# A change to a kernel

A Trainium2 kernel in Tile. Each change is traced through the code before it is run; then its result is given, and at the end why.

## The inputs

From the reference program:

~~~python
D_MODEL = 2048
BATCH = 1
SEQ = 256
DEPTH = 2
HEAD_DIM = 64
MIX_WIDTH = D_MODEL
RW_WIDTH = MIX_WIDTH // 2
AT_WIDTH = MIX_WIDTH - RW_WIDTH
RW_HEADS = RW_WIDTH // HEAD_DIM
AT_HEADS = AT_WIDTH // HEAD_DIM
GQA_GROUP = 4
AT_KV_HEADS = AT_HEADS // GQA_GROUP
KV_WIDTH = AT_KV_HEADS * HEAD_DIM
DECAY_RANK = max(32, int(round(1.8 * D_MODEL ** 0.5 / 32)) * 32)
ICLR_RANK = DECAY_RANK
WINDOW = 128
BLOCK = 128
ROPE_THETA = 10000.0
NORM_EPS = 1e-6
LNX_EPS = 64e-5
RW_SHIFT_WIDTH = 3 * RW_WIDTH + DECAY_RANK + ICLR_RANK
IN_COLS = RW_SHIFT_WIDTH + RW_WIDTH + AT_WIDTH + 2 * KV_WIDTH + AT_WIDTH
kernel_name = "hybrid_rwkv7_swa_sink_encoder"
_drawn_inputs = setup_inputs
def setup_inputs(seed: int = 0) -> dict:
    key = jax.random.key(seed)
    ks = jax.random.split(key, 18)
    f32 = jnp.float32
    nrm = lambda k, shape, s: jax.random.normal(k, shape, f32) * s
    x = nrm(ks[0], (BATCH, SEQ, D_MODEL), 1.0)
    positions = (jnp.arange(SEQ, dtype=jnp.int32)[None, :]
                 + jax.random.randint(ks[1], (BATCH, 1), 0, 1024, dtype=jnp.int32))
    norm_g = 1.0 + nrm(ks[2], (DEPTH, D_MODEL), 0.02)
    w_in = nrm(ks[3], (DEPTH, D_MODEL, IN_COLS), D_MODEL ** -0.5)
    shift_mu = jax.random.uniform(ks[4], (DEPTH, 2, RW_SHIFT_WIDTH), f32, 0.0, 0.5)
    profile = jnp.tile(-6.5 + 5.0 * jnp.linspace(0.0, 1.0, HEAD_DIM, dtype=f32) ** 0.85, RW_HEADS)
    w0 = profile + nrm(ks[5], (DEPTH, 2, RW_WIDTH), 0.1)
    decay_up = nrm(ks[6], (DEPTH, 2, DECAY_RANK, RW_WIDTH), 0.5 * DECAY_RANK ** -0.5)
    a0 = nrm(ks[7], (DEPTH, 2, RW_WIDTH), 0.1)
    iclr_up = nrm(ks[8], (DEPTH, 2, ICLR_RANK, RW_WIDTH), 0.5 * ICLR_RANK ** -0.5)
    k_k = 0.85 + nrm(ks[9], (DEPTH, RW_WIDTH), 0.02)
    k_a = 1.0 + nrm(ks[10], (DEPTH, RW_WIDTH), 0.02)
    r_k = nrm(ks[11], (DEPTH, RW_HEADS, HEAD_DIM), 0.1)
    lnx_g = 1.0 + nrm(ks[12], (DEPTH, RW_WIDTH), 0.02)
    lnx_b = nrm(ks[13], (DEPTH, RW_WIDTH), 0.02)
    sink = nrm(ks[14], (DEPTH, AT_HEADS), 0.5)
    w_out = nrm(ks[15], (DEPTH, MIX_WIDTH, D_MODEL), MIX_WIDTH ** -0.5)
    final_g = 1.0 + nrm(ks[16], (D_MODEL,), 0.02)
    return {"x": x, "positions": positions, "norm_g": norm_g, "w_in": w_in, "shift_mu": shift_mu,
            "w0": w0, "decay_up": decay_up, "a0": a0, "iclr_up": iclr_up, "k_k": k_k, "k_a": k_a,
            "r_k": r_k, "lnx_g": lnx_g, "lnx_b": lnx_b, "sink": sink, "w_out": w_out,
            "final_g": final_g}
def setup_inputs(seed=0):
    import zlib
    import numpy as np
    out = dict(_drawn_inputs(seed))
    spreads = {}
    factors = {'decay_up': 4.253,
     'k_k': 5.065,
     'k_a': 4.067,
     'lnx_g': 4.904,
     'lnx_b': 4.629,
     'sink': 8.0,
     'final_g': 2.905}
    for name, (base, spread) in spreads.items():
        noise = np.random.default_rng([zlib.crc32(name.encode()), seed]).standard_normal(out[name].shape)
        drawn = base * np.exp(spread * noise) if base else spread * noise
        out[name] = jnp.asarray(drawn.astype(out[name].dtype))
    for name, factor in factors.items():
        out[name] = (out[name] * factor).astype(out[name].dtype)
    return out
~~~

## The kernel

This version passes the check below. Parts that the changes do not touch are left out, as marked.

~~~python
from contextlib import ExitStack
import numpy as np
import concourse.bass as bass
import concourse.tile as tile
from concourse import mybir
from concourse._compat import with_exitstack
F32 = mybir.dt.float32
F32R = mybir.dt.float32r
F16 = mybir.dt.float16
U8 = mybir.dt.uint8
I32 = mybir.dt.int32
AF = mybir.ActivationFunctionType
ALU = mybir.AluOpType
AX = mybir.AxisListType
PSUM = bass.MemoryType.PSUM
D = 2048
T = 256
DEPTH = 2
RW = 1024
NKT = D // 128
NP = 8
RANK = 96
NORM_EPS = 1e-6
LNX_EPS = 64e-5
CHUNK = 64
NC = T // CHUNK
DECAY_C = -0.5 * float(np.exp(-0.5))
NEG = -1e30
P_NG, P_MU0, P_MU1, P_KK, P_KA, P_RK, P_LG, P_LB, P_A0 = 0, 16, 42, 68, 76, 84, 92, 100, 108
P_N = 124
NSH = 26
def _layout():
    names = ["ident", "ones", "bones", "bones2", "cen", "trif", "trib", "gmf", "gmb"]
    off = {n: 128 * i for i, n in enumerate(names)}
    n = 128 * len(names)
    off["band"] = n
    n += 512
    off["inv"] = n
    off["sgn"] = n + 1
    n += 2
    off["lvl"] = n
    n += 64 * len(LEVELS)
    off["eye"] = n
    return off, n + 64
MAGIC = 12582912.0
PI_IN = 3.1415925
def split_const(v, bits, n):
    parts = []
    rest = float(v)
    for i in range(n):
        q = 2.0 ** (int(np.floor(np.log2(abs(rest)))) - bits + 1)
        p = np.round(rest / q) * q if i < n - 1 else float(np.float32(rest))
        parts.append(float(p))
        rest -= p
    return parts
LEVELS = [1, 2, 4, 8, 16, 32]
C_OFF, C_N = _layout()
C_KEEP = C_OFF["lvl"]
# ... lines 59 to 95 left out
def hybrid_trunk_kernel(ctx, tc, xT, wi, wv, wo, par, fing, dup, iup, sink, pos, cst, out):
    nc = tc.nc
    V, A, G, PE, SY = nc.vector, nc.scalar, nc.gpsimd, nc.tensor, nc.sync
    def pool(name, bufs, **kw):
        return ctx.enter_context(tc.tile_pool(name=name, bufs=bufs, **kw))
    ctx.enter_context(tc.manual_schedule(engines={mybir.EngineType.PE}))
    cp = pool("cp", 1)
    wrp = pool("wrp", 3)
    wsp = pool("wsp", 2)
    sp = pool("sp", 1)
    big = pool("big", 4)
    dram = pool("dram", 1, space=bass.MemoryType.DRAM)
    ps_main = pool("ps_main", 3, space=PSUM)
    ps_c = pool("ps_c", 1, space=PSUM)
    ps_w = pool("ps_w", 3, space=PSUM)
    def wbank(name):
        return ps_w.tile([128, 512], F32, tag="w", name=name)
    def st(tag, shape, dt=F32, bufs=1):
        return sp.tile([128, *shape], dt, tag=tag, name=tag, bufs=bufs)
    half = (slice(0, 64), slice(64, 128))
    NL = len(LEVELS)
    PR = cp.tile([128, DEPTH, P_N], F32, name="PR")
    C = cp.tile([128, C_KEEP], F32, name="C")
    cc = lambda n, w=128: C[:, C_OFF[n] : C_OFF[n] + w]
    ident, ones, bones, bones2, cen = (cc(n) for n in ("ident", "ones", "bones", "bones2", "cen"))
# ... lines 121 to 123 left out
    def bigt(dt, name):
        return big.tile([128, NKT, T], dt, tag="big", name=name)
    def x_square(ACC, x, k):
        if k == 0:
            A.activation(ACC, x, AF.Square)
        else:
            sq = st("mf", [T])
            A.activation(sq, x, AF.Square)
            V.tensor_tensor(ACC, ACC, sq, op=ALU.add)
    def x_split(XH, XL, x, k, l):
        g = PR[:, l, P_NG + k : P_NG + k + 1]
        A.activation(XH[:, k, :], x, AF.Copy, scale=g)
        V.scalar_tensor_tensor(XL[:, k, :], x, g, XH[:, k, :].bitcast(F32), op0=ALU.mult, op1=ALU.subtract)
    def rms(ACC):
        pr = wbank("pr")
        for b in range(2):
            PE.matmul(pr[:, b : b + 1], ACC[:, b * 128 : (b + 1) * 128], ones[:, 0:1], start=True, stop=True)
        rt = st("rt", [2])
        V.tensor_scalar(rt, pr[:, 0:2], 1.0 / D, NORM_EPS, op0=ALU.mult, op1=ALU.add)
        G.tensor_tensor(rt, rt, mhalf[:, 0:2], op=ALU.pow)
        dg = st("dg", [2, 128])
        pb = wbank("pb")
        for b in range(2):
            V.tensor_scalar(dg[:, b, :], ident, rt[:, b : b + 1], None, op0=ALU.mult)
            PE.matmul(pb[:, b * 128 : (b + 1) * 128], ones, dg[:, b, :], start=True, stop=True)
        rb = st("rb", [T])
        A.activation(rb, pb[:, 0:T], AF.Copy)
        return rt, rb
    def wload(src):
        raw = wrp.tile([128, 1024], F32, tag="raw", name="raw")
        SY.dma_start(out=raw, in_=src)
        return raw
    def wsplit(raw):
        hi = wsp.tile([128, 1024], F32R, tag="hi", name="hi")
        lo = wsp.tile([128, 1024], F32R, tag="lo", name="lo")
        A.activation(hi, raw, AF.Copy)
        V.tensor_tensor(lo, raw, hi.bitcast(F32), op=ALU.subtract)
        return hi, lo
    def halves(src, first=None):
        return [lambda: wsplit(first if first is not None else wload(src[0])), lambda: wsplit(wload(src[1]))]
    class Stream:
        def __init__(self):
            self.q = []
            self.ready = None
        def add(self, load, steps, done=None):
            self.q.append((load, steps, done))
        def left(self):
            return sum(len(x[1]) for x in self.q)
        def run(self, n=None):
            n = self.left() if n is None else n
            while n > 0 and self.q:
                load, steps, done = self.q[0]
                w = self.ready if self.ready is not None else load()
                self.ready = None
                if not isinstance(w, list):
                    w = [w]
                if len(w) == 1:
                    w.append(self.q[1][0]() if len(self.q) > 1 else None)
                while steps and n > 0:
                    steps.pop(0)(w[0])
                    n -= 1
                if steps:
                    self.ready = w
                else:
                    self.q.pop(0)
                    self.ready = w[1]
                    if done:
                        done()
    S = Stream()
    def gemm(src, rh, rl, evac, first=None, begin=None):
        box = []
        def step(kk):
            def f(w):
                if not box:
                    box.append(ps_main.tile([128, T], F32, tag="m", name="pm"))
                    if begin:
                        begin()
                pm = box[0]
                k = kk % 8
                wh, wl = w[0][:, k * 128 : (k + 1) * 128], w[1][:, k * 128 : (k + 1) * 128]
                PE.matmul(pm, wh, rh[:, kk, :], start=(kk == 0), stop=False)
                PE.matmul(pm, wh, rl[:, kk, :], start=False, stop=False)
                PE.matmul(pm, wl, rh[:, kk, :], start=False, stop=(kk == 15))
            return f
        ld = halves(src, first)
        S.add(ld[0], [step(k) for k in range(8)])
        S.add(ld[1], [step(k) for k in range(8, 16)], lambda: evac(box[0]))
    first_w = wload(wi[0, 0, 0])
    XH, XL = bigt(F32R, "XH"), bigt(F32R, "XL")
    ACC = st("acc", [T])
    SY.dma_start(out=PR, in_=par.rearrange("l p n -> p l n"))
    xs = []
    for k in range(NKT):
        x = st("x", [T], bufs=3)
        SY.dma_start(out=x, in_=xT[:, k, :])
        x_split(XH, XL, x, k, 0)
        x_square(ACC, x, k)
    SY.dma_start(out=C, in_=cst[:, 0:C_KEEP])
    mhalf = cp.tile([128, 4], F32, name="mhalf")
    V.memset(mhalf, -0.5)
    DP = cp.tile([128, DEPTH, NSH + 8 + 8 + 16], F32, name="DP")
    LV = cp.tile([128, NL, 512], U8, name="LV")
    EYE = cp.tile([128, 64], F16, name="EYE")
    FG = cp.tile([128, NKT], F32, name="FG")
    SK = cp.tile([128, DEPTH * 16], F32, name="SK")
    COS = cp.tile([128, T], F32, name="COS")
    SIN = cp.tile([128, T], F32, name="SIN")
    def setup():
        posi = st("t1", [T], I32, bufs=3)
        SY.dma_start(out=posi, in_=pos.to_broadcast([128, T]))
        SY.dma_start(out=FG, in_=fing)
        SY.dma_start(out=SK, in_=sink.to_broadcast([128, DEPTH * 16]))
        cin = st("mv", [C_N - C_KEEP], bufs=2)
        SY.dma_start(out=cin, in_=cst[:, C_KEEP:C_N])
        for l in range(DEPTH):
            s = DP[:, l, 0:NSH]
            V.tensor_tensor(s, PR[:, l, P_MU0 : P_MU0 + NSH], PR[:, l, P_MU1 : P_MU1 + NSH], op=ALU.add)
            V.tensor_scalar(s, s, -1.0, 1.0, op0=ALU.mult, op1=ALU.add)
            h = DP[:, l, NSH : NSH + 8]
            V.tensor_scalar(h, PR[:, l, P_KA : P_KA + 8], 0.5, None, op0=ALU.mult)
            V.tensor_scalar(DP[:, l, NSH + 8 : NSH + 16], h, -1.0, 1.0, op0=ALU.mult, op1=ALU.add)
            V.tensor_scalar(DP[:, l, NSH + 16 : NSH + 32], PR[:, l, P_A0 : P_A0 + 16], 0.5, None, op0=ALU.mult)
        V.tensor_scalar(SK, SK, 8.0, None, op0=ALU.mult)
        yield
        ang = st("g", [T], bufs=2)
        nn = st("g", [T], bufs=2)
        V.tensor_copy(ang, posi)
        V.tensor_scalar(ang, ang, C[:, C_OFF["inv"] : C_OFF["inv"] + 1], None, op0=ALU.mult)
        def reduce_by(dst, src, period, bits, shift):
            V.tensor_scalar(nn, src, 1.0 / period, shift, op0=ALU.mult, op1=ALU.add)
            V.tensor_scalar(nn, nn, MAGIC, MAGIC, op0=ALU.add, op1=ALU.subtract)
            cur = src
            for p in split_const(period, bits, 4):
                V.scalar_tensor_tensor(dst, nn, -p, cur, op0=ALU.mult, op1=ALU.add)
                cur = dst
        two_pi = 2.0 * np.pi
        reduce_by(ang, ang, two_pi * 4096.0, 7, 0.0)
        for dst, shift, add in ((SIN, 0.0, 0.0), (COS, 0.25, np.pi / 2)):
            reduce_by(dst, ang, two_pi, 11, shift)
            if add:
                V.tensor_scalar(dst, dst, float(add), None, op0=ALU.add)
            V.tensor_scalar(dst, dst, PI_IN, -PI_IN, op0=ALU.min, op1=ALU.max)
            A.activation(dst, dst, AF.Sin)
        V.tensor_scalar(SIN, SIN, C[:, C_OFF["sgn"] : C_OFF["sgn"] + 1], None, op0=ALU.mult)
        yield
        V.tensor_copy(
            LV.rearrange("p l (n x) -> p l n x", x=32),
            cin[:, 0 : 64 * NL].rearrange("p (l s x) -> p l s x", s=2, x=32)[:, :, 0, :].unsqueeze(2).to_broadcast([128, NL, 16, 32]),
        )
        V.tensor_copy(
            LV.rearrange("p l (n x) -> p l n x", x=32)[:, :, 8:16, :],
            cin[:, 0 : 64 * NL].rearrange("p (l s x) -> p l s x", s=2, x=32)[:, :, 1, :].unsqueeze(2).to_broadcast([128, NL, 8, 32]),
        )
        V.tensor_copy(EYE, cin[:, 64 * NL : 64 * NL + 64])
        yield
    def window(n, *gens):
        gens = [[iter(g), m, 0] for g, m in gens]
        groups = max([m for _, m, _ in gens], default=1)
        done = 0
        for i in range(groups):
            for e in gens:
                while e[2] * groups < (i + 1) * e[1]:
                    next(e[0], None)
                    e[2] += 1
            upto = n * (i + 1) // groups
            S.run(upto - done)
            done = upto
        for e in gens:
            for _ in e[0]:
                pass
    xin = xT
    for l in range(DEPTH):
        prm = lambda o, j: PR[:, l, o + j : o + j + 1]
        dpm = lambda o, j: DP[:, l, o + j : o + j + 1]
        rt, rb = rms(ACC)
        MH, ML = bigt(F32R, "MH"), bigt(F32R, "ML")
        ct = [0]
        def inproj(evac, first=None):
            s = wi[l, ct[0]]
            ct[0] += 1
            gemm(s, XH, XL, evac, first)
        def shift_evac(j, dst):
            def evac(pm):
                u = st("u", [T], bufs=2)
                V.tensor_tensor(u, pm, rb, op=ALU.mult)
                A.activation(dst, u, AF.Identity, scale=dpm(0, j))
                V.scalar_tensor_tensor(dst[:, 1:T], u[:, 0 : T - 1], prm(P_MU0, j), dst[:, 1:T], op0=ALU.mult, op1=ALU.add)
                V.scalar_tensor_tensor(dst[:, 0 : T - 1], u[:, 1:T], prm(P_MU1, j), dst[:, 0 : T - 1], op0=ALU.mult, op1=ALU.add)
            return evac
        def silu_evac(dst):
            def evac(pm):
                g = st("g", [T], bufs=2)
                th = st("g", [T], bufs=2)
                V.tensor_tensor(g, pm, rb, op=ALU.mult)
                A.activation(th, g, AF.Tanh, scale=0.5)
                V.scalar_tensor_tensor(dst, th, 1.0, g, op0=ALU.add, op1=ALU.mult)
            return evac
        def mix_split(j, y, g2):
            mf = st("mf", [T])
            V.scalar_tensor_tensor(mf, y, 0.5, g2, op0=ALU.mult, op1=ALU.mult)
            A.activation(MH[:, j, :], mf, AF.Copy)
            V.tensor_tensor(ML[:, j, :], mf, MH[:, j, :].bitcast(F32), op=ALU.subtract)
        TW = st("TW", [T])
        XA = st("XA", [T])
        xw = st("r", [T], bufs=3)
        def xw_evac(pm):
            shift_evac(24, xw)(pm)
            A.activation(TW[0:RANK, :], xw[0:RANK, :], AF.Tanh)
            V.memset(TW[RANK : RANK + 1, :], 1.0)
        inproj(xw_evac, first_w if l == 0 else None)
        inproj(shift_evac(25, XA))
        def pair_gemms(p, t):
            for n, b in (("k", 2), ("v", 3), ("r", 3), ("gr", 3)):
                t[n] = st(n, [T], bufs=b)
            iu = t["iu"] = st("iu", [2, 128], bufs=2)
            SY.dma_start(out=iu[0:RANK], in_=iup[l, :, :, p * 128 : (p + 1) * 128].rearrange("d r c -> r d c"))
            du = t["du"] = st("du", [2, 128], bufs=2)
            SY.dma_start(out=du[0 : RANK + 1], in_=dup[l, :, :, p * 128 : (p + 1) * 128].rearrange("d r c -> r d c"))
            inproj(shift_evac(p, t["k"]))
            inproj(shift_evac(8 + p, t["v"]))
            inproj(shift_evac(16 + p, t["r"]))
            inproj(silu_evac(t["gr"]))
        def scan_a(p, t):
            K, VV, R, iu, du = t["k"], t["v"], t["r"], t["iu"], t["du"]
            dd = lambda x: x.rearrange("p (d x) -> p d x", d=2)
            two = lambda x: x.unsqueeze(1).to_broadcast([128, 2, T])
            c8 = lambda x: x.rearrange("p (n j) -> p n j", j=64)
            pz = wbank("pz")
            for d in range(2):
                for b in range(2):
                    PE.matmul(pz[:, (2 * d + b) * 128 : (2 * d + b + 1) * 128], TW[0 : RANK + 1, b * 128 : (b + 1) * 128], du[0 : RANK + 1, d, :], start=True, stop=True)
            LW = st("lw", [2, 2, 128])
            lwf = LW.rearrange("p d b x -> p (d b x)")
            A.activation(lwf, pz, AF.Tanh, scale=0.5)
            V.tensor_scalar(lwf, lwf, 1.0, None, op0=ALU.add)
            pa = wbank("pa")
            for d in range(2):
                PE.matmul(pa[:, d * T : (d + 1) * T], iu[0:RANK, d, :], XA[0:RANK, :], start=True, stop=True)
            TH = st("th", [2 * T])
            for d in range(2):
                A.activation(TH[:, d * T : (d + 1) * T], pa[:, d * T : (d + 1) * T], AF.Tanh, scale=0.5, bias=dpm(NSH + 16, d * 8 + p))
            sq = st("t1", [T], bufs=3)
            A.activation(sq, K, AF.Square, scale=prm(P_KK, p))
            KR = st("kr", [T])
            A.activation(KR, K, AF.Identity, scale=prm(P_KK, p))
            yield
            pk = wbank("pk")
            PE.matmul(pk[:, 0:T], bones2, sq, start=True, stop=True)
            pl = wbank("pl")
            for d in range(2):
                for b in range(2):
                    PE.matmul(pl[:, d * 256 + b * 128 : d * 256 + (b + 1) * 128], LW[:, d, b, :], tri[d], start=True, stop=True)
            PP = st("pp", [2, NC, 64])
            IP = st("ip", [2, NC, 64])
            A.activation(PP.rearrange("p d c j -> p (d c j)"), pl, AF.Exp)
            A.activation(IP.rearrange("p d c j -> p (d c j)"), pl, AF.Exp, scale=-1.0)
            KD = st("kd", [T])
            V.reciprocal(KD, pk[:, 0:T])
            V.scalar_tensor_tensor(KD, KD, 0.5e24, KR, op0=ALU.min, op1=ALU.mult)
            yield
            MV = st("mv", [2, NC, 2, 64], bufs=2)
            BK = st("bk", [2, NC, 3, 64])
            km = st("km", [2 * T])
            kr4 = KR.rearrange("p (c j) -> p c j", j=64)
            V.scalar_tensor_tensor(MV[:, 0, :, 0, 1:64], PP[:, 0, :, 0:63], -1.0, kr4[:, :, 1:64], op0=ALU.mult, op1=ALU.mult)
            V.scalar_tensor_tensor(MV[:, 1, :, 0, 0:63], PP[:, 1, :, 1:64], -1.0, kr4[:, :, 0:63], op0=ALU.mult, op1=ALU.mult)
            A.activation(MV[:, 0, :, 0, 0:1], kr4[:, :, 0:1], AF.Copy, scale=-1.0)
            A.activation(MV[:, 1, :, 0, 63:64], kr4[:, :, 63:64], AF.Copy, scale=-1.0)
            A.activation(km, TH, AF.Identity, scale=dpm(NSH, p), bias=dpm(NSH + 8, p))
            V.scalar_tensor_tensor(dd(TH), dd(TH), 1.0, two(KD), op0=ALU.add, op1=ALU.mult)
            BK8 = BK.rearrange("p d c s j -> p (d c) s j")
            IP8 = IP.rearrange("p d c j -> p (d c) j")
            V.tensor_tensor(BK8[:, :, 1, :], c8(TH), IP8, op=ALU.mult)
            V.tensor_tensor(dd(km), dd(km), two(K), op=ALU.mult)
            V.tensor_tensor(BK8[:, :, 2, :], c8(km), IP8, op=ALU.mult)
            A.activation(BK8[64:128, :, 0, :], BK8[64:128, :, 2, :], AF.Copy)
            V.tensor_tensor(
                MV[:, :, :, 1, :], R.rearrange("p (c j) -> p c j", j=64).unsqueeze(1).to_broadcast([128, 2, NC, 64]), PP, op=ALU.mult
            )
            PC = st("pc", [2, NC], bufs=2)
            A.activation(PC[:, 0, :], PP[:, 0, :, 63], AF.Copy)
            A.activation(PC[:, 1, :], PP[:, 1, :, 0], AF.Copy)
            yield
            GE = [st(f"ge{h}", [2, NC, 2, 64], bufs=2) for h in range(2)]
            AT = st("at", [2, NC, 64], F16)
            for d in range(2):
                for h in range(2):
                    pg = wbank("pg")
                    for c in range(NC):
                        PE.matmul(
                            pg[:, c * 128 : (c + 1) * 128],
# ... lines 415 to 418 left out
                    V.tensor_tensor(
                        GE[h][:, d].rearrange("p c s j -> p c (s j)"),
                        pg.rearrange("p (c x) -> p c x", c=NC),
                        gm[d].unsqueeze(1).to_broadcast([128, NC, 128]),
                        op=ALU.mult,
                    )
                yield
            for h in range(2):
                A.activation(AT[half[h]].rearrange("p d c j -> p (d c) j"), GE[h][half[h]].rearrange("p d c s j -> p (d c) s j")[:, :, 0, :], AF.Copy)
            TV = st("tv", [2, 2, NC * 64], F16)
            V.tensor_copy(TV.rearrange("p s d (c j) -> p (s d c) j", j=64), EYE.unsqueeze(1).to_broadcast([128, 16, 64]))
            yield
            hb = [(d, c, h) for d in range(2) for c in range(NC) for h in range(2)]
            Tm = lambda d: TV[:, d, d]
            Vm = lambda d: TV[:, 1 - d, d]
            for li, b in enumerate(LEVELS):
                sub = lambda x, o: x.rearrange("p (n two b) -> p n two b", two=2, b=b)[:, :, o, :]
                blk = lambda x: x.rearrange("p (n b) -> p n b", b=b)
                mk = [blk(LV[:, li, s * 256 : (s + 1) * 256]) for s in range(2)]
                pq = wbank("pq")
# ... lines 439 to 449 left out
                Q = st("q16", [2, NC * 64], F16)
# ... lines 451 to 470 left out
            FN = st("q16", [2, NC * 64], F16)
# ... lines 472 to 477 left out
            VF = st("vf", [2, NC * 64])
            for d in range(2):
                V.scalar_tensor_tensor(VF[:, d], Vm(d), 2.0, pn[:, d * T : (d + 1) * T], op0=ALU.mult, op1=ALU.add)
            for h in range(2):
                for d in range(2):
                    c3 = slice(1, 4) if d == 0 else slice(0, 3)
                    A.activation(GE[h][half[h], d, c3, 0, :], MV[half[h], d, c3, 0, :], AF.Copy)
            BT = st("bt", [2, 2, 3, 64])
            for h in range(2):
                pt = wbank("pt")
                for d in range(2):
                    for i in range(3):
                        PE.transpose(
                            pt[:, (d * 3 + i) * 64 : (d * 3 + i + 1) * 64],
                            BK[half[h], d, order[d][i], 1 - h : 3 - h, :].rearrange("p s j -> p (s j)"),
                            ident[half[h], half[h]],
                        )
                A.activation(BT[:, h].rearrange("p d i j -> p (d i j)"), pt[:, 0:384], AF.Copy)
            yield
            SUV = st("suv", [2, NC, 2, 64])
            pv = wbank("pv")
            for b in range(2):
                PE.matmul(pv[:, b * 128 : (b + 1) * 128], VV[:, b * 128 : (b + 1) * 128], cen, start=True, stop=True)
            for h in range(2):
                for q in range(2):
                    dst = SUV[half[1 - h], :, :, h, :].rearrange("p d (b q) j -> p d b q j", q=2)[:, :, :, q, :]
                    src = pv[half[q], 0:T].rearrange("p (b x) -> p b x", b=2)[:, :, h * 64 : h * 64 + 64]
                    for d in range(2):
                        if q:
                            A.activation(dst[:, d], src, AF.Copy)
                        else:
                            V.tensor_copy(dst[:, d], src)
            V.tensor_tensor(km[:, 0:T], km[:, 0:T], km[:, T : 2 * T], op=ALU.add)
            V.scalar_tensor_tensor(km[:, 0:T], km[:, 0:T], prm(P_RK, p), R, op0=ALU.mult, op1=ALU.mult)
            pb = wbank("pbn")
            PE.matmul(pb[:, 0:T], bones, km[:, 0:T], start=True, stop=True)
            bv = st("bv", [T], bufs=2)
            V.tensor_tensor(bv, pb[:, 0:T], VV, op=ALU.mult)
            t.update(GE=GE, MV=MV, VF=VF, BT=BT, SUV=SUV, PC=PC, bv=bv)
            yield
        order = (list(range(NC)), list(range(NC - 1, -1, -1)))
        cs = lambda c: slice(c * 64, (c + 1) * 64)
        def scan_b(p, t):
            GE, MV, VF, BT, SUV, PC, bv = (t[n] for n in ("GE", "MV", "VF", "BT", "SUV", "PC", "bv"))
            py = ps_c.tile([128, NC, 64], F32, tag="y", name="py")
            V.memset(py, 0.0)
            for i in range(NC):
                pc = ps_c.tile([128, 3, 2, 64], F32, tag="c", name="pcc")
# ... lines 526 to 532 left out
                RH = st("rh", [2, 64], bufs=2)
# ... lines 534 to 577 left out
            for c in range(NC):
                for h in range(2):
                    PE.matmul(pz[half[h], cs(c)], ysq[half[h], c, :], ident[half[h], half[h]], start=True, stop=True)
            Zt = st("t1", [T], bufs=3)
            A.activation(Zt, pz[:, 0:T], AF.Identity, scale=prm(P_LG, p), bias=prm(P_LB, p))
            V.tensor_tensor(Zt, Zt, bv, op=ALU.add)
            mix_split(p, Zt, t["gr"])
            yield
        NA, NB = 20, 18
        ts = [dict() for _ in range(NP)]
        pair_gemms(0, ts[0])
        if l == 0:
            window(32, (setup(), 3))
        S.run()
        for p in range(1, NP):
            pair_gemms(p, ts[p])
            window(S.left(), *([(scan_b(p - 2, ts[p - 2]), NB)] if p > 1 else []), (scan_a(p - 1, ts[p - 1]), NA))
        CR = st("cr", [T])
        SR = st("sr", [T])
        KA = st("KA", [2, T])
        VA = st("VA", [2, 256])
        def rope_evac(dst):
            def evac(pm):
                raw = st("u", [T], bufs=2)
                rot = st("rrot", [T])
                A.activation(raw, pm, AF.Copy)
                for q in range(4):
                    SY.dma_start(out=rot[q * 32 : q * 32 + 32, :], in_=raw[(q ^ 1) * 32 : (q ^ 1) * 32 + 32, :])
                V.tensor_tensor(raw, raw, CR, op=ALU.mult)
                V.tensor_tensor(rot, rot, SR, op=ALU.mult)
                V.tensor_tensor(dst, raw, rot, op=ALU.add)
            return evac
        def kv_gemms():
            V.tensor_tensor(CR, COS, rb, op=ALU.mult)
            V.tensor_tensor(SR, SIN, rb, op=ALU.mult)
            for m in range(2):
                inproj(rope_evac(KA[:, m, :]))
            pvs = []
            def step(kk, b):
                def f(w):
                    if not pvs:
                        pvs.extend(ps_main.tile([128, T], F32, tag="m", name="pva") for _ in range(2))
                    k = kk % 4
                    wh, wl = (x[:, k * 256 : (k + 1) * 256] for x in w)
                    tb = slice(b * 128, (b + 1) * 128)
                    PE.matmul(pvs[b], XH[:, kk, tb], wh, start=(kk == 0), stop=False)
                    PE.matmul(pvs[b], XH[:, kk, tb], wl, start=False, stop=False)
                    PE.matmul(pvs[b], XL[:, kk, tb], wh, start=False, stop=(kk == 15))
                return f
            def done():
                for b in range(2):
                    V.tensor_scalar(VA[:, b, :], pvs[b], rt[:, b : b + 1], None, op0=ALU.mult)
            for qt in range(4):
                S.add(
                    lambda qt=qt: wsplit(wload(wv[l, qt])),
                    [step(qt * 4 + k, b) for k in range(4) for b in range(2)],
                    done if qt == 3 else None,
                )
        def q_gemms(j, t):
            t["q"] = st("qa", [T], bufs=2)
            t["g"] = st("g2", [T], bufs=2)
            inproj(rope_evac(t["q"]))
            inproj(silu_evac(t["g"]))
        def attend(j, t):
            m, g = divmod(j, 4)
            QA = t["q"]
            po = ps_c.tile([128, T], F32, tag="c", name="po")
            Ss = []
            for h in range(2):
                hd = l * 16 + (2 * m + h) * 4 + g
                ps = wbank("pscr")
                for q in range(2):
                    PE.matmul(ps[:, q * 256 : (q + 1) * 256], QA[half[h], q * 128 : (q + 1) * 128], KA[half[h], m, :], start=True, stop=True)
                Sc = st("mv", [2, 264], bufs=2)
                mx = st("mx", [2], bufs=2)
                A.activation(Sc[:, :, 256:257], SK[:, hd : hd + 1].unsqueeze(1).to_broadcast([128, 2, 1]), AF.Copy)
                for q in range(2):
                    V.tensor_tensor_reduce(
                        out=Sc[:, q, 0:256], in0=ps[:, q * 256 : (q + 1) * 256], in1=band[:, q * 256 : (q + 1) * 256],
                        scale=1.0, scalar=-3e38, op0=ALU.add, op1=ALU.max, accum_out=mx[:, q : q + 1],
                    )
                V.tensor_scalar(mx, mx, SK[:, hd : hd + 1], -0.125, op0=ALU.max, op1=ALU.mult)
                den = st("den", [2], bufs=2)
                for q in range(2):
                    A.activation(Sc[:, q, 0:257], Sc[:, q, 0:257], AF.Exp, scale=0.125, bias=mx[:, q : q + 1], accum_out=den[:, q : q + 1])
                V.reciprocal(den, den)
                for q in range(2):
                    V.tensor_scalar(Sc[:, q, 0:256], Sc[:, q, 0:256], den[:, q : q + 1], None, op0=ALU.mult)
                Ss.append(Sc)
                yield
            for h in range(2):
                Sc = Ss[h]
                kv = 2 * m + h
                ppt = wbank("ppt")
                for kb in range(2):
                    for q in range(2):
                        PE.transpose(ppt[:, kb * 256 + q * 128 : kb * 256 + (q + 1) * 128], Sc[:, q, kb * 128 : (kb + 1) * 128], ident)
                PT = st("pp", [2, 256])
                A.activation(PT.rearrange("p a b -> p (a b)"), ppt, AF.Copy)
                yield
                for kb in range(2):
                    PE.matmul(po[half[h], :], VA[:, kb, kv * 64 : (kv + 1) * 64], PT[:, kb, :], start=(kb == 0), stop=(kb == 1))
            mix_split(8 + j, po, t["g"])
            yield
        tq = [dict() for _ in range(8)]
        kv_gemms()
        window(S.left(), (scan_b(NP - 2, ts[NP - 2]), NB), (scan_a(NP - 1, ts[NP - 1]), NA))
        q_gemms(0, tq[0])
        window(S.left(), (scan_b(NP - 1, ts[NP - 1]), NB))
        for j in range(1, 8):
            q_gemms(j, tq[j])
            window(S.left(), (attend(j - 1, tq[j - 1]), 5))
        last_layer = l + 1 == DEPTH
        ACC = st("acc", [T])
        if last_layer:
            X2 = bigt(F32, "X2")
        else:
            XH, XL = bigt(F32R, "XH"), bigt(F32R, "XL")
            xd = dram.tile([128, NKT, T], F32, tag="xd", name="xd")
        def out_evac(k):
            xs = []
            def begin():
                xs.append(st("x", [T], bufs=3))
                SY.dma_start(out=xs[0], in_=xin[:, k, :])
            def evac(pm):
                xo = xs[0]
                x = X2[:, k, :] if last_layer else xo
                V.tensor_tensor(x, pm, xo, op=ALU.add)
                if not last_layer:
                    x_split(XH, XL, x, k, l + 1)
                    SY.dma_start(out=xd[:, k, :], in_=x)
                x_square(ACC, x, k)
                if last_layer:
                    A.activation(x, x, AF.Identity, scale=FG[:, k : k + 1])
            return evac, begin
        for k in range(NKT):
            ev, be = out_evac(k)
            gemm(wo[l, k], MH, ML, ev, begin=be)
        window(7, (attend(7, tq[7]), 5))
        S.run()
        if not last_layer:
            xin = xd
    rt, rb = rms(ACC)
    for q in range(4):
        for k in range(4 * q, 4 * q + 4):
# ... lines 723 to 725 left out
_KV_HEADS = 4
def _arrays(x, positions, norm_g, w_in, shift_mu, w0, decay_up, a0, iclr_up, k_k, k_a, r_k, lnx_g, lnx_b, sink, w_out, final_g):
    f = lambda a: np.asarray(a)
    x, w_in, w_out, shift_mu = f(x), f(w_in), f(w_out), f(shift_mu)
    L = w_in.shape[0]
    SH = 3 * RW + 2 * RANK
# ... lines 732 to 740 left out
    def tile_of(w, cols):
        t = np.zeros((L, D, 128), w.dtype)
        t[:, :, : len(cols)] = w[:, :, cols]
        return t.reshape(L, 2, 8, 128, 128).transpose(0, 1, 3, 2, 4).reshape(L, 2, 128, 1024)
# ... lines 745 to 750 left out
    wi = np.stack([tile_of(w_in, c) for c in tiles], 1)
# ... lines 752 to 783 left out
def kernel(**inputs):
    import concourse.bacc as bacc
    from concourse.bass_utils import run_bass_kernel_spmd
    arrays = {n: np.ascontiguousarray(a) for n, a in _arrays(**inputs).items()}
    nc = bacc.Bacc("TRN2", target_bir_lowering=False, num_devices=1)
    args = [nc.dram_tensor(n, a.shape, mybir.dt.from_np(a.dtype), kind="ExternalInput").ap() for n, a in arrays.items()]
    out = nc.dram_tensor("out", (128, NKT, T), F32, kind="ExternalOutput").ap()
    with tile.TileContext(nc) as tc:
        hybrid_trunk_kernel(tc, *args, out)
    r = run_bass_kernel_spmd(nc, [arrays], core_ids=[0])
    o = np.asarray(r.results[0]["out"])
    return np.ascontiguousarray(o.transpose(1, 0, 2).reshape(D, T).T).reshape(1, T, D)
~~~

## The check

Each version is built for the chip and then run in the instruction-level simulator with its race detector on. The run must end, and the outputs must be finite and agree with the reference within bounds. A version can fail by a data race, a semaphore race, a deadlock, NaN or inf, wrong values, a read of memory that it has not written, or a refusal by the build. The simulator fills memory that was never written with NaN and refuses most reads of bytes that still belong to an earlier tile. Tile gives a tile its slot at its first write; tiles of one tag take their slots in the order in which the code first writes them, while other ready work may be reordered; a deadlock over slots is found when the kernel is built.

## Change 1, to the kernel above

~~~diff
--- before.py
+++ after.py
@@ -29,6 +29,11 @@
 P_NG, P_MU0, P_MU1, P_KK, P_KA, P_RK, P_LG, P_LB, P_A0 = 0, 16, 42, 68, 76, 84, 92, 100, 108
 P_N = 124
 NSH = 26
+QG0 = 2 + 4 * 8 + 2
+GROUPS = 16
+STAGE_B = (14, 0.05, 1.0)
+STAGE_I = (16, 0.0, 1.0)
+STAGE_P = (4, 0.3, 0.7)
 def _layout():
     names = ["ident", "ones", "bones", "bones2", "cen", "trif", "trib", "gmf", "gmb"]
     off = {n: 128 * i for i, n in enumerate(names)}
@@ -105,9 +110,9 @@
     sp = pool("sp", 1)
     big = pool("big", 4)
     dram = pool("dram", 1, space=bass.MemoryType.DRAM)
-    ps_main = pool("ps_main", 3, space=PSUM)
+    ps_main = pool("ps_main", 2, space=PSUM)
     ps_c = pool("ps_c", 1, space=PSUM)
-    ps_w = pool("ps_w", 3, space=PSUM)
+    ps_w = pool("ps_w", 4, space=PSUM)
     def wbank(name):
         return ps_w.tile([128, 512], F32, tag="w", name=name)
     def st(tag, shape, dt=F32, bufs=1):
@@ -214,7 +219,7 @@
     SY.dma_start(out=PR, in_=par.rearrange("l p n -> p l n"))
     xs = []
     for k in range(NKT):
-        x = st("x", [T], bufs=3)
+        x = st("vg", [T], bufs=8)
         SY.dma_start(out=x, in_=xT[:, k, :])
         x_split(XH, XL, x, k, 0)
         x_square(ACC, x, k)
@@ -233,7 +238,7 @@
         SY.dma_start(out=posi, in_=pos.to_broadcast([128, T]))
         SY.dma_start(out=FG, in_=fing)
         SY.dma_start(out=SK, in_=sink.to_broadcast([128, DEPTH * 16]))
-        cin = st("mv", [C_N - C_KEEP], bufs=2)
+        cin = st("mv", [C_N - C_KEEP], bufs=3)
         SY.dma_start(out=cin, in_=cst[:, C_KEEP:C_N])
         for l in range(DEPTH):
             s = DP[:, l, 0:NSH]
@@ -276,31 +281,27 @@
         )
         V.tensor_copy(EYE, cin[:, 64 * NL : 64 * NL + 64])
         yield
-    def window(n, *gens):
-        gens = [[iter(g), m, 0] for g, m in gens]
-        groups = max([m for _, m, _ in gens], default=1)
+    def window(groups, *gens, n=None):
+        n = S.left() if n is None else n
+        gens = [[iter(g), m, a, b, 0] for g, m, a, b in gens]
         done = 0
         for i in range(groups):
             for e in gens:
-                while e[2] * groups < (i + 1) * e[1]:
+                while e[4] < e[1] and (e[2] + (e[3] - e[2]) * e[4] / e[1]) * groups < i + 1 - 1e-6:
                     next(e[0], None)
-                    e[2] += 1
+                    e[4] += 1
             upto = n * (i + 1) // groups
             S.run(upto - done)
             done = upto
-        for e in gens:
-            for _ in e[0]:
-                pass
     xin = xT
     for l in range(DEPTH):
         prm = lambda o, j: PR[:, l, o + j : o + j + 1]
         dpm = lambda o, j: DP[:, l, o + j : o + j + 1]
-        rt, rb = rms(ACC)
         MH, ML = bigt(F32R, "MH"), bigt(F32R, "ML")
         ct = [0]
-        def inproj(evac, first=None):
-            s = wi[l, ct[0]]
-            ct[0] += 1
+        def inproj(evac, first=None, at=None):
+            s = wi[l, QG0 + at if at is not None else ct[0]]
+            ct[0] += at is None
             gemm(s, XH, XL, evac, first)
         def shift_evac(j, dst):
             def evac(pm):
@@ -325,16 +326,22 @@
             V.tensor_tensor(ML[:, j, :], mf, MH[:, j, :].bitcast(F32), op=ALU.subtract)
         TW = st("TW", [T])
         XA = st("XA", [T])
-        xw = st("r", [T], bufs=3)
+        xw = st("kr", [T], bufs=4)
         def xw_evac(pm):
             shift_evac(24, xw)(pm)
             A.activation(TW[0:RANK, :], xw[0:RANK, :], AF.Tanh)
             V.memset(TW[RANK : RANK + 1, :], 1.0)
         inproj(xw_evac, first_w if l == 0 else None)
         inproj(shift_evac(25, XA))
+        S.run(12)
+        rt, rb = rms(ACC)
+        order = (list(range(NC)), list(range(NC - 1, -1, -1)))
+        cs = lambda c: slice(c * 64, (c + 1) * 64)
         def pair_gemms(p, t):
-            for n, b in (("k", 2), ("v", 3), ("r", 3), ("gr", 3)):
-                t[n] = st(n, [T], bufs=b)
+            for n in ("k", "r"):
+                t[n] = st("kr", [T], bufs=4)
+            for n in ("v", "gr"):
+                t[n] = st("vg", [T], bufs=8)
             iu = t["iu"] = st("iu", [2, 128], bufs=2)
             SY.dma_start(out=iu[0:RANK], in_=iup[l, :, :, p * 128 : (p + 1) * 128].rearrange("d r c -> r d c"))
             du = t["du"] = st("du", [2, 128], bufs=2)
@@ -343,7 +350,7 @@
             inproj(shift_evac(8 + p, t["v"]))
             inproj(shift_evac(16 + p, t["r"]))
             inproj(silu_evac(t["gr"]))
-        def scan_a(p, t):
+        def scan_p(p, t):
             K, VV, R, iu, du = t["k"], t["v"], t["r"], t["iu"], t["du"]
             dd = lambda x: x.rearrange("p (d x) -> p d x", d=2)
             two = lambda x: x.unsqueeze(1).to_broadcast([128, 2, T])
@@ -352,8 +359,8 @@
             for d in range(2):
                 for b in range(2):
                     PE.matmul(pz[:, (2 * d + b) * 128 : (2 * d + b + 1) * 128], TW[0 : RANK + 1, b * 128 : (b + 1) * 128], du[0 : RANK + 1, d, :], start=True, stop=True)
-            LW = st("lw", [2, 2, 128])
-            lwf = LW.rearrange("p d b x -> p (d b x)")
+            lwf = st("lw", [2 * T])
+            LW = lwf.rearrange("p (d b x) -> p d b x", d=2, b=2)
             A.activation(lwf, pz, AF.Tanh, scale=0.5)
             V.tensor_scalar(lwf, lwf, 1.0, None, op0=ALU.add)
             pa = wbank("pa")
@@ -364,7 +371,7 @@
                 A.activation(TH[:, d * T : (d + 1) * T], pa[:, d * T : (d + 1) * T], AF.Tanh, scale=0.5, bias=dpm(NSH + 16, d * 8 + p))
             sq = st("t1", [T], bufs=3)
             A.activation(sq, K, AF.Square, scale=prm(P_KK, p))
-            KR = st("kr", [T])
+            KR = st("kkr", [T])
             A.activation(KR, K, AF.Identity, scale=prm(P_KK, p))
             yield
             pk = wbank("pk")
@@ -381,9 +388,9 @@
             V.reciprocal(KD, pk[:, 0:T])
             V.scalar_tensor_tensor(KD, KD, 0.5e24, KR, op0=ALU.min, op1=ALU.mult)
             yield
-            MV = st("mv", [2, NC, 2, 64], bufs=2)
+            MV = st("mv", [2, NC, 2, 64], bufs=3)
             BK = st("bk", [2, NC, 3, 64])
-            km = st("km", [2 * T])
+            km = st("lw", [2 * T])
             kr4 = KR.rearrange("p (c j) -> p c j", j=64)
             V.scalar_tensor_tensor(MV[:, 0, :, 0, 1:64], PP[:, 0, :, 0:63], -1.0, kr4[:, :, 1:64], op0=ALU.mult, op1=ALU.mult)
             V.scalar_tensor_tensor(MV[:, 1, :, 0, 0:63], PP[:, 1, :, 1:64], -1.0, kr4[:, :, 0:63], op0=ALU.mult, op1=ALU.mult)
@@ -400,10 +407,20 @@
             V.tensor_tensor(
                 MV[:, :, :, 1, :], R.rearrange("p (c j) -> p c j", j=64).unsqueeze(1).to_broadcast([128, 2, NC, 64]), PP, op=ALU.mult
             )
-            PC = st("pc", [2, NC], bufs=2)
+            PC = st("pc", [2, NC], bufs=3)
             A.activation(PC[:, 0, :], PP[:, 0, :, 63], AF.Copy)
             A.activation(PC[:, 1, :], PP[:, 1, :, 0], AF.Copy)
             yield
+            V.tensor_tensor(km[:, 0:T], km[:, 0:T], km[:, T : 2 * T], op=ALU.add)
+            V.scalar_tensor_tensor(km[:, 0:T], km[:, 0:T], prm(P_RK, p), R, op0=ALU.mult, op1=ALU.mult)
+            pb = wbank("pbn")
+            PE.matmul(pb[:, 0:T], bones, km[:, 0:T], start=True, stop=True)
+            bv = st("bv", [T], bufs=3)
+            V.tensor_tensor(bv, pb[:, 0:T], VV, op=ALU.mult)
+            t.update(BK=BK, MV=MV, PC=PC, bv=bv)
+            yield
+        def scan_i(p, t):
+            VV, BK, MV = t["v"], t["BK"], t["MV"]
             GE = [st(f"ge{h}", [2, NC, 2, 64], bufs=2) for h in range(2)]
             AT = st("at", [2, NC, 64], F16)
             for d in range(2):
@@ -422,11 +439,24 @@
                         gm[d].unsqueeze(1).to_broadcast([128, NC, 128]),
                         op=ALU.mult,
                     )
-                yield
+                if d == 0:
+                    yield
+            BT = st("bt", [2, 2, 3, 64], bufs=2)
+            for h in range(2):
+                pt = wbank("pt")
+                for d in range(2):
+                    for i in range(3):
+                        PE.transpose(
+                            pt[:, (d * 3 + i) * 64 : (d * 3 + i + 1) * 64],
+                            BK[half[h], d, order[d][i], 1 - h : 3 - h, :].rearrange("p s j -> p (s j)"),
+                            ident[half[h], half[h]],
+                        )
+                A.activation(BT[:, h].rearrange("p d i j -> p (d i j)"), pt[:, 0:384], AF.Copy)
             for h in range(2):
                 A.activation(AT[half[h]].rearrange("p d c j -> p (d c) j"), GE[h][half[h]].rearrange("p d c s j -> p (d c) s j")[:, :, 0, :], AF.Copy)
             TV = st("tv", [2, 2, NC * 64], F16)
             V.tensor_copy(TV.rearrange("p s d (c j) -> p (s d c) j", j=64), EYE.unsqueeze(1).to_broadcast([128, 16, 64]))
+            t.update(GE=GE, BT=BT)
             yield
             hb = [(d, c, h) for d in range(2) for c in range(NC) for h in range(2)]
             Tm = lambda d: TV[:, d, d]
@@ -482,18 +512,8 @@
                 for d in range(2):
                     c3 = slice(1, 4) if d == 0 else slice(0, 3)
                     A.activation(GE[h][half[h], d, c3, 0, :], MV[half[h], d, c3, 0, :], AF.Copy)
-            BT = st("bt", [2, 2, 3, 64])
-            for h in range(2):
-                pt = wbank("pt")
-                for d in range(2):
-                    for i in range(3):
-                        PE.transpose(
-                            pt[:, (d * 3 + i) * 64 : (d * 3 + i + 1) * 64],
-                            BK[half[h], d, order[d][i], 1 - h : 3 - h, :].rearrange("p s j -> p (s j)"),
-                            ident[half[h], half[h]],
-                        )
-                A.activation(BT[:, h].rearrange("p d i j -> p (d i j)"), pt[:, 0:384], AF.Copy)
-            yield
+            yield
+            t["VF"] = VF
             SUV = st("suv", [2, NC, 2, 64])
             pv = wbank("pv")
             for b in range(2):
@@ -507,16 +527,8 @@
                             A.activation(dst[:, d], src, AF.Copy)
                         else:
                             V.tensor_copy(dst[:, d], src)
-            V.tensor_tensor(km[:, 0:T], km[:, 0:T], km[:, T : 2 * T], op=ALU.add)
-            V.scalar_tensor_tensor(km[:, 0:T], km[:, 0:T], prm(P_RK, p), R, op0=ALU.mult, op1=ALU.mult)
-            pb = wbank("pbn")
-            PE.matmul(pb[:, 0:T], bones, km[:, 0:T], start=True, stop=True)
-            bv = st("bv", [T], bufs=2)
-            V.tensor_tensor(bv, pb[:, 0:T], VV, op=ALU.mult)
-            t.update(GE=GE, MV=MV, VF=VF, BT=BT, SUV=SUV, PC=PC, bv=bv)
-            yield
-        order = (list(range(NC)), list(range(NC - 1, -1, -1)))
-        cs = lambda c: slice(c * 64, (c + 1) * 64)
+            t["SUV"] = SUV
+            yield
         def scan_b(p, t):
             GE, MV, VF, BT, SUV, PC, bv = (t[n] for n in ("GE", "MV", "VF", "BT", "SUV", "PC", "bv"))
             py = ps_c.tile([128, NC, 64], F32, tag="y", name="py")
@@ -583,21 +595,31 @@
             V.tensor_tensor(Zt, Zt, bv, op=ALU.add)
             mix_split(p, Zt, t["gr"])
             yield
-        NA, NB = 20, 18
         ts = [dict() for _ in range(NP)]
-        pair_gemms(0, ts[0])
+        def scans(w):
+            gens = []
+            if 0 <= w - 3 < NP:
+                gens.append((scan_b(w - 3, ts[w - 3]), *STAGE_B))
+            if 0 <= w - 2 < NP:
+                gens.append((scan_i(w - 2, ts[w - 2]), *STAGE_I))
+            if 0 <= w - 1 < NP:
+                gens.append((scan_p(w - 1, ts[w - 1]), *STAGE_P))
+            return gens
         if l == 0:
-            window(32, (setup(), 3))
-        S.run()
-        for p in range(1, NP):
-            pair_gemms(p, ts[p])
-            window(S.left(), *([(scan_b(p - 2, ts[p - 2]), NB)] if p > 1 else []), (scan_a(p - 1, ts[p - 1]), NA))
-        CR = st("cr", [T])
-        SR = st("sr", [T])
+            window(8, (setup(), 3, 0, 0.5))
+        for w in range(NP):
+            pair_gemms(w, ts[w])
+            window(GROUPS, *scans(w))
         KA = st("KA", [2, T])
         VA = st("VA", [2, 256])
+        rope = []
         def rope_evac(dst):
             def evac(pm):
+                if not rope:
+                    rope.extend((st("TW", [T]), st("XA", [T])))
+                    V.tensor_tensor(rope[0], COS, rb, op=ALU.mult)
+                    V.tensor_tensor(rope[1], SIN, rb, op=ALU.mult)
+                CR, SR = rope
                 raw = st("u", [T], bufs=2)
                 rot = st("rrot", [T])
                 A.activation(raw, pm, AF.Copy)
@@ -608,10 +630,6 @@
                 V.tensor_tensor(dst, raw, rot, op=ALU.add)
             return evac
         def kv_gemms():
-            V.tensor_tensor(CR, COS, rb, op=ALU.mult)
-            V.tensor_tensor(SR, SIN, rb, op=ALU.mult)
-            for m in range(2):
-                inproj(rope_evac(KA[:, m, :]))
             pvs = []
             def step(kk, b):
                 def f(w):
@@ -633,22 +651,25 @@
                     [step(qt * 4 + k, b) for k in range(4) for b in range(2)],
                     done if qt == 3 else None,
                 )
-        def q_gemms(j, t):
-            t["q"] = st("qa", [T], bufs=2)
-            t["g"] = st("g2", [T], bufs=2)
-            inproj(rope_evac(t["q"]))
-            inproj(silu_evac(t["g"]))
+            for m in range(2):
+                inproj(rope_evac(KA[:, m, :]))
+        tq = [dict() for _ in range(8)]
+        def q_gemm(j):
+            tq[j]["q"] = st("kr", [T], bufs=4)
+            inproj(rope_evac(tq[j]["q"]), at=2 * j)
+        def g_gemm(j):
+            tq[j]["g"] = st("vg", [T], bufs=8)
+            inproj(silu_evac(tq[j]["g"]), at=2 * j + 1)
         def attend(j, t):
             m, g = divmod(j, 4)
             QA = t["q"]
-            po = ps_c.tile([128, T], F32, tag="c", name="po")
             Ss = []
             for h in range(2):
                 hd = l * 16 + (2 * m + h) * 4 + g
                 ps = wbank("pscr")
                 for q in range(2):
                     PE.matmul(ps[:, q * 256 : (q + 1) * 256], QA[half[h], q * 128 : (q + 1) * 128], KA[half[h], m, :], start=True, stop=True)
-                Sc = st("mv", [2, 264], bufs=2)
+                Sc = st("mv", [2, 264], bufs=3)
                 mx = st("mx", [2], bufs=2)
                 A.activation(Sc[:, :, 256:257], SK[:, hd : hd + 1].unsqueeze(1).to_broadcast([128, 2, 1]), AF.Copy)
                 for q in range(2):
@@ -665,28 +686,38 @@
                     V.tensor_scalar(Sc[:, q, 0:256], Sc[:, q, 0:256], den[:, q : q + 1], None, op0=ALU.mult)
                 Ss.append(Sc)
                 yield
+            PT = []
             for h in range(2):
-                Sc = Ss[h]
-                kv = 2 * m + h
                 ppt = wbank("ppt")
                 for kb in range(2):
                     for q in range(2):
-                        PE.transpose(ppt[:, kb * 256 + q * 128 : kb * 256 + (q + 1) * 128], Sc[:, q, kb * 128 : (kb + 1) * 128], ident)
-                PT = st("pp", [2, 256])
-                A.activation(PT.rearrange("p a b -> p (a b)"), ppt, AF.Copy)
+                        PE.transpose(ppt[:, kb * 256 + q * 128 : kb * 256 + (q + 1) * 128], Ss[h][:, q, kb * 128 : (kb + 1) * 128], ident)
+                PT.append(st("ip" if h else "pp", [2, 256]))
+                A.activation(PT[h].rearrange("p a b -> p (a b)"), ppt, AF.Copy)
                 yield
+            po = wbank("po")[:, 0:T]
+            for h in range(2):
+                kv = 2 * m + h
                 for kb in range(2):
-                    PE.matmul(po[half[h], :], VA[:, kb, kv * 64 : (kv + 1) * 64], PT[:, kb, :], start=(kb == 0), stop=(kb == 1))
+                    PE.matmul(po[half[h], :], VA[:, kb, kv * 64 : (kv + 1) * 64], PT[h][:, kb, :], start=(kb == 0), stop=(kb == 1))
             mix_split(8 + j, po, t["g"])
             yield
-        tq = [dict() for _ in range(8)]
+        def attends(*js):
+            for j in js:
+                yield from attend(j, tq[j])
         kv_gemms()
-        window(S.left(), (scan_b(NP - 2, ts[NP - 2]), NB), (scan_a(NP - 1, ts[NP - 1]), NA))
-        q_gemms(0, tq[0])
-        window(S.left(), (scan_b(NP - 1, ts[NP - 1]), NB))
-        for j in range(1, 8):
-            q_gemms(j, tq[j])
-            window(S.left(), (attend(j - 1, tq[j - 1]), 5))
+        window(GROUPS, *scans(NP))
+        for j in range(4):
+            q_gemm(j)
+        window(GROUPS, *scans(NP + 1))
+        g_gemm(0), q_gemm(4), g_gemm(1), q_gemm(5)
+        window(GROUPS, *scans(NP + 2), (attends(0, 1), 10, 0.1, 1))
+        g_gemm(2), q_gemm(6), g_gemm(3), q_gemm(7)
+        window(GROUPS, (attends(2, 3), 10, 0, 1))
+        late = attends(4, 5, 6, 7)
+        for j in range(4, 8):
+            g_gemm(j)
+        window(GROUPS, (late, 20, 0.07, 1.13))
         last_layer = l + 1 == DEPTH
         ACC = st("acc", [T])
         if last_layer:
@@ -697,7 +728,7 @@
         def out_evac(k):
             xs = []
             def begin():
-                xs.append(st("x", [T], bufs=3))
+                xs.append(st("vg", [T], bufs=8))
                 SY.dma_start(out=xs[0], in_=xin[:, k, :])
             def evac(pm):
                 xo = xs[0]
@@ -713,7 +744,7 @@
         for k in range(NKT):
             ev, be = out_evac(k)
             gemm(wo[l, k], MH, ML, ev, begin=be)
-        window(7, (attend(7, tq[7]), 5))
+        window(4, (late, 2, 0, 0.5), n=8)
         S.run()
         if not last_layer:
             xin = xd
~~~

### Trace

1. The hunks, in order.
 - Constants: `QG0 = 36`, `GROUPS = 16`, and stage tuples of 14, 16 and 4 steps.
 - PSUM: `ps_main` goes 3 to 2, `ps_w` goes 3 to 4.
 - Tags: `x`, `v`, `gr`, `g2` become `vg` (8). `k`, `r`, `xw`, `qa` become `kr` (4). The old `kr` becomes `kkr`, and `km` moves to `lw`. `mv`, `pc`, `bv` get 3 slots and `bt` gets 2.
 - `window` gets fractional start times and no longer drains its generators.
 - `inproj` gains `at`. `rms` moves after `S.run(12)`.
 - `scan_a` is split into `scan_p` and `scan_i`. The BT transposes move earlier, and the bonus term moves to `scan_p`.
 - The rope tables reuse tags `TW` and `XA`. V weights come first in `kv_gemms`, ahead of KA.
 - `attend` keeps both PT tiles (`pp`, `ip`) and puts `po` in tag `w`. The q/g order changes, and `late` spills into the output projection.

2. PSUM. `ps_main` 2 + `ps_c` (tags `y` and `c`) 2 + `ps_w` 4 = 8 banks, each at most 2 KiB: exactly the eight banks the Trainium skill gives. `po` no longer uses `c`, which `scan_b` still does. In `kv_gemms`, `pvs` takes both `m` slots. The next gemm's `pm` is written after `done()` has read both, and `done` needs only `rt`, so no later PE work is awaited.

3. SBUF. Old tags removed, in KiB: x 3, k 2, v 3, r 3, gr 3, kr 1, km 2, qa 2, g2 2, cr 1, sr 1 = 23. Added: kr 4, vg 8, kkr 1, one more mv of 4, bv 1, bt 3 = 21, plus 32 bytes of pc. The total falls.

4. `rms` after `S.run(12)`. Do the first steps need `rb`? Each gemm has 16 steps and calls `evac` only after step 16, so 12 steps call none. `rb` is looked up when `evac` runs, after `rt, rb = rms(ACC)`. In layer 0, 20 steps are left. `window(8, (setup(), 3, 0, 0.5))` runs setup part 0, which writes DP, at i=0, before 2 steps. Totals are then 5 at i=1, so the `xw` evac falls in i=1, after DP. Parts 1 and 2 come at i=1 and i=2. In layer 1 the 20 leftover steps join pair 0's window, and the first `scan_p` comes one window later. Closed.

5. Yield counts, as undrained generators could lose their tail. `setup` has 3. `scan_p` yields after KR, KD, PC and bv: 4. `attend` yields 2 + 2 + 1 = 5. Old `scan_a` shows 3 + 2 + 1 + 1 + 1 = 8, so NA = 20, if it is the real count, leaves 12 in the left-out level code. New `scan_i` shows 4, giving 16 = `STAGE_I`. `scan_b` is partly left out: NB was 18 and is now 14. The old `window` used `next(e[0], None)` and then drained, so 18 never had to equal the real count. If the real count exceeded 14, the last `mix_split(p, ...)` would never be emitted and `MH[:, p]` would be unwritten. The printed lines do not settle this. It stays an open risk.

6. Does 14 fit the schedule? Call 13 of `scan_b` is at (0.05 + 0.95*13/14)*16 = 14.9, so i=14. `scan_i` call 14, which writes single-slot `VF`, is at 14.0, and 14 < 14 - 1e-6 fails, so it is also i=14. `scan_b` is listed first in `scans`, so its reads of the old VF are emitted before the new write. `SUV`, also one slot, is written by call 15 at i=15. The three numbers fit together.

7. Tags over window W, which runs b(W-3), i(W-2), p(W-1).
 - `kr`: k, r of W-1 and W are four. `k` of W is written after 16 of 64 steps, with W-2's pair released in W-1. Fits.
 - `vg`: v of W-2..W and gr of W-3..W are 7 of 8.
 - `mv`, `pc`, `bv`: W-1, W-2, W-3 live, 3 of 3. The slot of W-4 was freed a window before.
 - `ge0`, `ge1`, `bt`: W-2 and W-3, 2 of 2.
 - `bk` has one slot: W-2 is read by `scan_i` calls 0 and 1 (i=0, i=1), and the next BK is written by `scan_p` call 2 at 0.5*16 = 8, so i=8. That needs no later read of BK, and the printed remainder has none because BT moved up.
 - `lw`: LW is last read by the `pl` matmuls in call 1; km is written in call 2 and last read by `bones` in call 3. No overlap.
 - `iu`, `du`: two slots, W written at its start, W-1 read at i=4. Fits.

8. The moved bonus sum reads `km`, `R` and `VV`. `km` has by then been multiplied by K and copied into BK, as in the old order. `bv` is stored in `t` before `scan_b`. The early `BT` reads slots 0..2 of BK: slot 0 on partitions 64 to 127 is filled by the `A.activation(BK8[64:128, :, 0, :], ...)` line, and half 0 reads slots 1 and 2. Every byte is written. `order` and `cs` are defined before the scans.

9. Rope tables in `TW` and `XA`. Are the old tiles still needed? Window 8 has 32 V steps and 32 KA steps, 4 a group. The first `rope_evac` follows step 48, i=11. The last old readers are in `scan_p(7)` call 0 at 4.8, i=4. The new TW is written only after those reads. The q evacs all end before layer 1's `xw_evac`.

10. Weight indices. `ct` gives 0, 1, then 32 for the pairs, then 34 and 35 for KA; `QG0 + 2*j` starts at 36 and g is one above. This is the old order of columns.

11. Attention windows. Window 10 runs g0, q4, g1, q5, with evacs after i=3, 7, 11, 15. `attend(0)` reads q0 at 1.6 and 3.04 (i=1, 3), before q4 takes its `kr` slot. Its mix is at 7.36, i=7, after g0. `attend(1)` reads q1 at 8.8 and 10.24, and its mix is at 14.56, after g1. MV of pair 7 plus two `Sc` tiles fill the three `mv` slots; the third `Sc` follows the transposes of `attend(0)`. The next window has mixes at 6.4 and 14.4, after g2 and g3, and q2, q3 are read before q6, q7 are written.

12. `late`. Mix calls 4, 9 and 14 fall at 4.51, 8.75 and 12.992, so i=4, 8, 12, each after g4, g5, g6 (ends of i=3, 7, 11). Call 17 is at 15.54; call 18 at 16.38 stays out. Two calls remain, and `window(4, (late, 2, 0, 0.5), n=8)` makes them at i=0 and i=1. Only kk 0..7 run there, reading `MH[:, 0..7]` from `scan_b`; kk=15 runs in `S.run()`, after `mix_split(15)`. Closed.

13. `po` is `wbank("po")[:, 0:T]`. The two heads write halves 0:64 and 64:128, different quadrants, and the skill page "PSUM — Partial Sum Buffer" makes `first_mm` clear only the written quadrants. `mix_split` has one PSUM input. `PT[0]` in `pp` and `PT[1]` in `ip` meet no `scan_p` after window 8.

14. Tag `w` with three generators. `scan_p` evacuates each bank before its yield, and so does each printed part of `scan_i` and `attend`. The third stream adds no held bank, and there is one more slot. Banks kept across yields in left-out code cannot be counted.

15. Weighing. No printed line gives a race, a missing slot or an unwritten read. The riskiest new accesses are the single-slot `VF` and `SUV`, closed by `STAGE_B` ending at i=14 ahead of `scan_i`, and the single-slot `BK`, closed by BT moving to call 1. The remaining doubt is the hidden yield count of `scan_b` against 14. The forecast is a pass.

Verdict before the run: it passes the check (chance of passing: 82 in 100).

### Result

The version passed the check.

## Why change 1 passed

A near version read memory that it had not written, or went out of bounds:

~~~text
RuntimeError: Attempt to read data for sbuf tensor vg_8722 (id: 820) accessed memory that's potentially conflicting with
  - vg_3482 (line 119, id: 364)
~~~

From that version to this one:

~~~diff
--- before.py
+++ after.py
@@ -718,5 +718,5 @@
         for j in range(4, 8):
             g_gemm(j)
-        window(GROUPS, (late, 20, 0.0, 1.1))
+        window(GROUPS, (late, 20, 0.07, 1.13))
         last_layer = l + 1 == DEPTH
         ACC = st("acc", [T])
~~~

The order that could most easily have broken is `late` against `g_gemm`. `attend` ends in `mix_split(8 + j, po, t["g"])`, and that tile is first written by `silu_evac`, which is emitted only after the gemm's sixteenth step. `window` advances its generators before `S.run(upto - done)`. The 64 steps over 16 groups give 4 a group, so g4, g5 and g6 exist after i=3, 7 and 11.

With `(late, 20, 0.07, 1.13)` the mixes, calls 4, 9 and 14, stand at 4.512, 8.752 and 12.992, hence i=4, 8 and 12, one group later each. g7 ends at i=15, and its mix is the last of the two calls left for `window(4, (late, 2, 0, 0.5), n=8)`.

The near version's `(late, 20, 0.0, 1.1)` puts the first two at 3.52 and 7.92, hence i=3 and i=7, when only 12 of 16 and 28 of 32 steps have been emitted. The read of `t["g"]` then precedes its first write. The message fits: a read of `vg_8722` meets memory of the earlier tile `vg_3482`. It is likely such a gate tile; the message does not name the reader. The deciding rule, a read emitted before the writer finds another tile's bytes, comes from the code and the message.

On a chip. No chip run of this version is shown, and a pass in the simulator leaves that open.

The trace in hindsight. The forecast was right. Step 12 decided it: its positions 4.51, 8.75 and 12.992 and the ends i=3, 7, 11 recount correctly. Step 8 has one false phrase, "copied into BK": the code multiplies `c8(km)` by `IP8` into `BK8[:, :, 2, :]`; its conclusion stands. Steps 5 and 6 inferred the 12 hidden yields of the level code from `NA`, and 14 calls for `scan_b` rested on left-out lines; step 14 rested on them for banks. The pass settles that 14 calls reach the last `mix_split` and that the banks suffice in the build. Step 15 ranked `VF` and `SUV` as riskiest, while the near run shows the `late` timing as a place that did break.

To carry over. Where fractional start times interleave generators with a step stream, compute the group of each consuming call and require it to be later than the group whose steps emit the producer's evacuation, since generators here advance before the group's steps.
